# A change to a kernel

A Trainium2 kernel in raw Bass. Each change is traced through the code before it is run; then its result is given, and at the end why.

## The inputs

From the reference program:

~~~python
D_MODEL = 1024
BATCH = 1
SEQ = 2048
DEPTH = 1
DEC_BATCH = 8
DEC_SEQ = 4
PAST_LEN = 2048
PAGE_SIZE = 128
W_GROUP = D_MODEL // 4
D_MIX = 4 * W_GROUP
N_HEADS = 4
HEAD_DIM = W_GROUP // N_HEADS
N_IN_COLS = 9 * W_GROUP
CONV_A = 4
CONV_B = 3
RGLRU_C = 8.0
POOL_WINDOWS = (2, 4, 8, 16)
POOL_BUF = max(POOL_WINDOWS) - 1
POOL_GROUP = W_GROUP // len(POOL_WINDOWS)
D_FF = 4 * D_MODEL
Q_BLOCK = 128
SB_BIAS_INIT = -7.0
ALPHA = (2.0 * DEPTH) ** 0.25
BETA = (8.0 * DEPTH) ** -0.25
LN_EPS = 1e-5
kernel_name = "hybrid_parallel_heads_decode_step"
~~~

The reference program's inputs, by name, type and shape:

~~~text
x_prompt: float32 [1, 2048, 1024]
x_sample: float32 [8, 4, 1024]
cache_k: float32 [1, 160, 128, 4, 64]
cache_v: float32 [1, 160, 128, 4, 64]
state_rglru_h: float32 [1, 8, 256]
state_conv_a: float32 [1, 8, 3, 256]
state_conv_b: float32 [1, 8, 2, 256]
state_pool: float32 [1, 8, 15, 256]
page_table: int32 [8, 16]
ln_in_g: float32 [1024]
ln_in_b: float32 [1024]
w_in: float32 [1, 1024, 2304]
conv_a_w: float32 [1, 4, 256]
conv_a_b: float32 [1, 256]
lru_wa: float32 [1, 4, 64, 64]
lru_ba: float32 [1, 256]
lru_wx: float32 [1, 4, 64, 64]
lru_bx: float32 [1, 256]
lru_lambda: float32 [1, 256]
conv_b_w: float32 [1, 3, 256]
sb_bias: float32 [1, 4]
pool_w: float32 [1, 4, 64, 64]
pool_scale: float32 [1, 256]
w_out: float32 [1, 1024, 1024]
ln1_g: float32 [1, 1024]
ln1_b: float32 [1, 1024]
w_ff1: float32 [1, 1024, 4096]
w_ff2: float32 [1, 4096, 1024]
ln2_g: float32 [1, 1024]
ln2_b: float32 [1, 1024]
~~~

## The kernel

This version passes the check below. Parts that the changes do not touch are left out, as marked.

~~~python
from contextlib import ExitStack, contextmanager
import numpy as np
import concourse.bass as bass
from concourse import mybir
F32 = mybir.dt.float32
F32R = mybir.dt.float32r
I32 = mybir.dt.int32
ACT = mybir.ActivationFunctionType
ALU = mybir.AluOpType
P = 128
D = 1024
KT = D // P
SEQ = 2048
DECB, DECT = 8, 4
SMP = DECB * DECT
TOK = SEQ + SMP
BLK = 416
NB = TOK // BLK
ROW = 104
# ... lines 20 to 35 left out
HD = 64
NH = 4
PAGE = 128
NPG = 16
PAST = NPG * PAGE
RING = 4
# ... lines 42 to 44 left out
CHW = 512
# ... lines 46 to 48 left out
BUFA, BUFB, BUFP = 3, 2, 15
# ... lines 50 to 55 left out
PCW, PCB, PBA, PBX, PLAM, PBW, PSC, PINV, NPV = 0, 4, 5, 6, 7, 8, 11, 12, 13
# ... lines 57 to 101 left out
SETS = [(c, h, a) for c in range(CH) for h in range(NH) for a in range(c, -1, -1)]
N_SETS, N_UNITS = len(SETS), 4 * len(SETS)
FIRST = [SETS.index((c, h, c)) for c in range(CH) for h in range(NH)]
FINAL = [SETS.index((c, h, 0)) for c in range(CH) for h in range(NH)]
# ... lines 106 to 109 left out
for _b, _n in enumerate(SHARE):
# ... lines 111 to 118 left out
P_AT = {pb: j for j, pb in enumerate(P_STEPS)}
STG = 4
STORES = [16 * len(range(u, N_P, STG)) for u in range(STG)]
PORD = [(XA, 0), (GA, 0), (XA, 1), (GA, 1), (XB, 0), (GC, 0), (GB, 0), (XP, 0), (XB, 1), (GC, 1), (GB, 1), (XP, 1)] + [
    (g, c) for g in (K, V, Q) for c in (0, 1)]
# ... lines 124 to 130 stand in the diff
LASTW = SEQ - (NB - 1) * BLK
SUNITS = 2 * 4 * DECB
K_AT, V_AT = 10, 33
# ... lines 134 to 143 left out
def build(nc, x_all, w_all, pvec, lnp, rows2, gates_a, gates_x, poolw, sbh, sbr, masks, ident_d, ck, cv, ptab,
          st_h, st_a, st_b, st_p, y_out, kv_out, so_out):
    ctx = ExitStack()
    with ctx:
        def sb(name, shape, dt=F32, stack=ctx):
            return stack.enter_context(nc.sbuf_tensor(name, shape, dt))
# ... lines 150 to 154 left out
        PS = ctx.enter_context(nc.psum_tensor("PS", [P, 8, 512], F32))
# ... lines 156 to 159 left out
        pv = sb("pv", [P, 2, NPV])
        ln_gb = sb("ln_gb", [P, 4, KT])
        mask = sb("mask", [P, DECT + 32])
        hs = sb("hs", [P, 2, DECB])
        bias_h = sb("bias_h", [P, NH + 1])
        nbias_h = sb("nbias_h", [P, NH + 1])
# ... lines 166 to 169 left out
        rstd = sb("rstd", [P, 4])
        nmr = sb("nmr", [P, 4])
# ... lines 172 to 179 stand in the diff
        with ExitStack() as e1:
            xha = sb("x_hi", [P, NB - 1, KT, BLK], F32R, e1)
            xla = sb("x_lo", [P, NB - 1, KT, BLK], F32R, e1)
            stage = sb("stage", [P, STG, BLK], F32, e1)
            with ExitStack() as e:
# ... lines 185 to 189 left out
                    rows_a = sb("rows_a", [P, NR, D], F32, f)
                    xf = sb("x_full", [P, 4, BLK], F32, f)
# ... lines 192 to 198 stand in the diff
                    at = sb("a_t", [P, BLK], F32, f)
                    ah_ = sb("a_state", [P, 2, BLK], F32, f)
# ... lines 201 to 203 left out
                    bu = sb("b_u", [P, LASTW + BUFB + DECB * (BUFB + DECT)], F32, f)
                    bo = sb("b_out", [P, BLK], F32, f)
                    dx = sb("d_x", [P, 2, LASTW + BUFP + DECB * (BUFP + DECT)], F32, f)
                    d1 = sb("d_sum_a", [P, LASTW + BUFP + DECB * (BUFP + DECT)], F32, f)
                    d2 = sb("d_sum_b", [P, LASTW + BUFP + DECB * (BUFP + DECT)], F32, f)
                    d5 = sb("d_mean", [P, BLK], F32, f)
# ... lines 210 to 215 stand in the diff
            return xla[:, b, :, :] if b < NB - 1 else xlb[:, :, :]
        def x_rows(b):
# ... lines 218 to 222 left out
        with ExitStack() as e:
# ... lines 224 to 228 left out
            hl = sb("h_lo", [P, KT, BLK], F32R, e)
            acc = sb("mlp_sum", [P, KT, BLK], F32, e)
# ... lines 231 to 236 stand in the diff
                pg = sb("pages", [P, RING, 4 * 2 * P], F32, e3)
            with ExitStack() as e3:
                yin = sb("y_block", [P, KT, BLK], F32, e3)
                sb("behind_y", [P, NR * D - KT * BLK], F32, e3)
                with ExitStack() as e4:
                    kst = sb("k_rows", [P, CHW], F32, e4)
                    khl = sb("k_hi_lo", [P, 2, 2, CHW], F32R, e4)
                    vst = sb("v_rows", [HD, CHW], F32, e4)
                    vhl = sb("v_hi_lo", [P, 4, P], F32R, e4)
                    qst = sb("q_rows", [P, CHW], F32, e4)
# ... lines 247 to 251 left out
                    ytm = sb("y_low_part", [HD, CHW], F32, e4)
                    ych = sb("y_head", [HD, CHW], F32, e4)
                with ExitStack() as e4:
                    ghl = sb("pages_hi_lo", [P, 2, 2, 4 * 2 * P], F32R, e4)
                    sS = sb("s_sample", [P, PAST + SMP], F32, e4)
                    kqs = sb("qkv_sample", [P, 6, SMP], F32, e4)
# ... lines 258 to 262 left out
                    with ExitStack() as e5:
                        nS = sb("n_sample", [P, PAST + SMP + 1], F32, e5)
                        qw = sb("q_windows", [P, 2368], F32R, e5)
                        zS = sb("z_sample", [P, CHW], F32, e5)
                        zlow = sb("z_low_part", [P, CHW], F32, e5)
                    with ExitStack() as e5:
                        wsp = sb("wT_sample", [P, NPG, DECB, 32], F32R, e5)
# ... lines 270 to 284 left out
        s_act, s_dve, s_pool = sem("act_own"), sem("dve_own"), sem("pool_own")
# ... lines 286 to 290 left out
        s_axc, s_agp, s_agev, s_aact, s_amade = sem("a_conv_made"), sem("a_gates_done"), sem("a_gates_evacuated"), sem("a_act_done"), sem("ya_made")
        s_bmade = sem("yb_made")
        s_dmean, s_dgp, s_dev = sem("d_mean_made"), sem("d_product_done"), sem("yd_made")
# ... lines 294 to 297 left out
        s_pt = sem("page_table_in")
# ... lines 299 to 301 left out
        s_pg = [sem(f"pages_in{n}") for n in range(RING)]
# ... lines 303 to 324 left out
        def wait_apart(eng, sem, value):
            eng.wait_ge(sem, value)
            eng.nop(nofuse=True)
# ... lines 328 to 330 left out
            def up(self, ins):
                ins.then_inc(self.sem, 1)
                self.n += 1
            def sync(self):
                wait_apart(self.eng, self.sem, self.base + self.n)
            def op(self, ins):
                self.up(ins)
                self.sync()
# ... lines 339 to 348 left out
        def _(sp):
# ... lines 350 to 357 left out
            def load_rows(b):
                if b >= 2:
                    sp.wait_ge(s_bt, (b - 1) * KT)
                for j in range(NR):
                    at = b * BLK + j * ROW
                    sp.dma_start(x_rows(b)[0:ROW, j, :], x_all[at:at + ROW]).then_inc(s_xin[b % 2], 16)
# ... lines 364 to 381 left out
            const(pv[:, :, :], pvec)
            const(mask[:, :], masks)
            const(bias_h[:, 0:NH], sbh)
            const(bias_h[:, NH:NH + 1], sbr)
# ... lines 386 to 403 left out
            for c in range(2):
                for n, src in enumerate((gates_a, gates_x, poolw)):
                    for h in range(2):
                        const(gsel[HD * h:HD * h + HD, c, n, HD * h:HD * h + HD], src[2 * c + h])
            assert n_const[0] == CONST_ALL
            for j in range((NB - 1) * GRP, N_P):
                p, b = P_STEPS[j]
                store_stage(j)
                if b == NB - 1 and p < 2:
# ... lines 413 to 419 stand in the diff
                sp.wait_ge(m, 16 * NB * 2)
            def load_weights(n):
                sp.wait_ge(s_wl, n + (NC_IN - 1))
                sp.dma_start(raw[:, n % 2, :], w_all[tile_at(n)]).then_inc(s_raw[n % 2], 16)
            load_weights(2)
            load_weights(3)
# ... lines 426 to 431 stand in the diff
                if w:
                    sp.wait_ge(s_qlo, w)
                for half in range(2):
                    sp.dma_start(qst[HD * half:HD * half + HD, :], rows).then_inc(s_qin, 16)
            def load_k(v):
                c, h, a = SETS[v]
                rows = kv_out[h // 2, HD * (h % 2):HD * (h % 2) + HD, a * CHW:(a + 1) * CHW]
                if v:
                    sp.wait_ge(s_klo, v)
                for half in range(2):
                    sp.dma_start(kst[HD * half:HD * half + HD, :], rows).then_inc(s_kin2, 16)
            def load_v(v):
# ... lines 444 to 446 left out
                sp.dma_start(vst[:, :], kv_out[2 + h // 2, HD * (h % 2):HD * (h % 2) + HD, a * CHW:(a + 1) * CHW]).then_inc(s_vin2, 16)
            def attention(tau):
# ... lines 449 to 454 left out
                if tau % 4 == 3 and (tau - 7) // 4 in FINAL:
                    w = FINAL.index((tau - 7) // 4)
                    c, h = divmod(w, NH)
                    sp.wait_ge(s_yc, w + 1)
                    sp.dma_start(y_d[4 + h // 2, HD * (h % 2):HD * (h % 2) + HD, c * CHW:(c + 1) * CHW], ych[:, :]).then_inc(s_yc_st, 16)
            def cols(b):
                return slice(b * BLK, (b + 1) * BLK)
# ... lines 462 to 483 left out
            def sample_inputs():
                sp.wait_ge(s_yc_st, 16 * CH * NH)
                sp.wait_ge(s_pt, 16)
                for c in range(2):
                    for n, src in enumerate((proj_d[AT[Q, c]], kv_out[c], kv_out[2 + c])):
                        sp.dma_start(kqs[:, 2 * n + c, :], src[:, SEQ:TOK]).then_inc(s_kqs, 16)
            def sample_pages(u):
# ... lines 491 to 496 left out
                ids = [sp.value_load(ptb[0:1, b * NPG + c * 4 + g:b * NPG + c * 4 + g + 1], min_val=0, max_val=cv.shape[0] - 1)
                       for g in range(4)]
                if u >= RING:
                    sp.wait_ge(s_ktr if u - RING < 32 else s_glo, u - RING + 1)
                for g, page in enumerate(ids):
                    sp.dma_start(pg[:, u % RING, g * 2 * P:(g + 1) * 2 * P], src[bass.ds(page, 1)].rearrange("o p n -> p (o n)")).then_inc(
                        s_pg[u % RING], 16)
# ... lines 504 to 515 left out
            for n in range(N_STEPS):
# ... lines 517 to 532 left out
                if b == 3:
                    if r == 0:
                        sample_inputs()
                    if r == 9:
# ... lines 537 to 543 stand in the diff
                        for c in range(2):
                            sp.dma_start(y_d[4 + c, :, SEQ:TOK], ycs[:, c, :]).then_inc(s_yst, 16)
            for j in range(NR):
# ... lines 547 to 549 left out
        def _(pe):
# ... lines 551 to 581 left out
                    project(b * GRP + p)
            def a_gates(n):
                pe.wait_ge(s_axc, n + 1)
# ... lines 585 to 591 stand in the diff
                    pe.wait_ge(s_dev, n)
                pe.matmul(PS[:, 5, 0:BLK], gsel[:, n // NB, 2, :], d5[:, :], start=True, stop=True).then_inc(s_dgp, 1)
            pe.wait_ge(s_const, CONST_ALL)
# ... lines 595 to 602 stand in the diff
            pe.wait_ge(s_dev, 2 * NB)
            pe.wait_ge(s_sel, 1)
            def scores(t):
# ... lines 606 to 613 left out
                q = qs[:, (c * NH + h) % 2, i * P:(i + 1) * P]
# ... lines 615 to 627 left out
            def turn_v(v):
# ... lines 629 to 631 left out
                for j in range(4):
                    ins = pe.transpose(PS[:, 4, j * HD:(j + 1) * HD], vst[:, j * P:(j + 1) * P], ident[0:HD, 0:HD])
# ... lines 634 to 660 left out
            def sample_new():
# ... lines 662 to 667 left out
                pe.wait_ge(s_yc, CH * NH)
# ... lines 669 to 675 left out
            def sample_turn(u):
                pe.wait_ge(s_pg[u % RING], 64 * (u // RING + 1))
# ... lines 678 to 731 left out
            def sample(r):
                if r == K_AT - 1:
                    sample_new()
                for u in range(2 * (r - 1 - K_AT), 2 * (r - K_AT)):
                    if 0 <= u < 32:
                        sample_scores(u)
                for u in range(2 * (r - K_AT), 2 * (r - K_AT) + 2):
                    if 0 <= u < 32:
                        sample_turn(u)
                if 0 <= r - (K_AT + 19) < 4:
                    sample_w_turn(r - (K_AT + 19))
                for m in range(2 * (r - 1 - V_AT), 2 * (r - V_AT)):
                    if 0 <= m < 32:
                        sample_values(m)
                if r - V_AT >= 3 and (r - V_AT - 3) % 2 == 0 and (r - V_AT - 3) // 2 < DECB:
                    sample_pairs((r - V_AT - 3) // 2)
# ... lines 748 to 838 left out
        def _(act):
# ... lines 840 to 845 left out
            def norm(src, dst, j, col):
                act.activation(dst, src, ACT.Identity, bias=nmr[0:ROW, col:col + 1], scale=rstd[0:ROW, col:col + 1]).then_inc(s_nat, 1)
# ... lines 848 to 854 left out
            def block_back(b, ks):
                for k in ks:
                    if k % 2 == 0:
# ... lines 858 to 862 left out
                        act.activation(xf[:, k % 4, :], PS[:, 4 + k % 4, 0:BLK], ACT.Identity, bias=ln_gb[:, 1, k:k + 1],
# ... lines 864 to 897 left out
            def a_act(n):
                c, b = divmod(n, NB)
                if n:
                    act.wait_ge(s_amade, n)
                act.wait_ge(s_agp, 2 * n + 1)
                own.up(act.activation(ar[:, :], PS[:, 6, 0:BLK], ACT.Sigmoid, bias=pv[:, c, PBA:PBA + 1]))
                act.sem_inc(s_agev, 1)
                act.wait_ge(s_agp, 2 * n + 2)
                act.activation(ai[:, :], PS[:, 7, 0:BLK], ACT.Sigmoid, bias=pv[:, c, PBX:PBX + 1]).then_inc(s_agev, 1)
                own.sync()
                own.op(act.activation(ar[:, :], ar[:, :], ACT.Tanh, scale=lam[:, c, 7:8]))
                act.activation(aq[:, :], ar[:, :], ACT.Sqrt)
                act.wait_ge(s_ain[n % 2], A_IN[n])
                act.activation(ag[:, n % 2, :], ag[:, n % 2, :], ACT.Gelu_apprx_tanh).then_inc(s_aact, 1)
            def d_act(n):
                act.wait_ge(s_dgp, n + 1)
                if n:
                    act.wait_ge(s_mst[2], 16 * n)
                act.activation(d6[:, :], PS[:, 5, 0:BLK], ACT.Copy, bias=0.0, scale=pv[:, n // NB, PSC:PSC + 1]).then_inc(s_dev, 1)
            for j in range((NB - 1) * GRP, N_P):
# ... lines 918 to 927 left out
                    split_hi(p + 4)
                if b == NB - 1 and p >= GRP:
# ... lines 930 to 937 stand in the diff
                    act.wait_ge(s_z, 4 * FIRST[w - 1])
                act.activation(qs[:, w % 2, :], qst[:, :], ACT.Copy).then_inc(s_qhi, 1)
# ... lines 940 to 944 left out
            def round_v(v):
# ... lines 946 to 948 left out
                act.activation(vhl[:, :, 0:HD], PS[:, 4, 0:4 * HD].rearrange("p (j d) -> p j d", d=HD), ACT.Copy).then_inc(s_vhi, 1)
            def sigmoids(t):
# ... lines 951 to 955 left out
                act.activation(sP[:, t % 3, 0:w], PS[:, 6, 0:w], ACT.Sigmoid, scale=HD ** -0.5, bias=bias_h[:, h:h + 1])
# ... lines 957 to 959 left out
                act.activation(nP[:, t % 6, 0:w], PS[:, 6, 0:w], ACT.Sigmoid, scale=-HD ** -0.5, bias=nbias_h[:, h:h + 1]).then_inc(s_sn, 1)
# ... lines 961 to 968 left out
            def low_part(w):
# ... lines 970 to 972 left out
                act.activation(ytm[:, :], PS[HD:P, 3, :], ACT.Copy).then_inc(s_ylow, 1)
# ... lines 974 to 1042 left out
            def z_low(e):
# ... lines 1044 to 1049 left out
                half = e % 2
                w = SMP if e < 2 else CHW
                at_ = half * SMP if e < 2 else 0
                act.activation(zlow[HD * half:HD * half + HD, 0:w], PS[HD - HD * half:P - HD * half, 3, at_:at_ + w], ACT.Copy).then_inc(s_zlow, 1)
            def sample_sigmoids(c):
# ... lines 1055 to 1058 left out
                act.activation(nS[:, cols], zS[:, 0:w], ACT.Sigmoid, bias=nbias_h[:, NH:NH + 1], scale=-HD ** -0.5).then_inc(s_sns, 1)
            def pages_hi(u):
# ... lines 1061 to 1063 left out
                else:
                    act.wait_ge(s_pg[u % RING], 64 * (u // RING + 1))
# ... lines 1066 to 1081 left out
            def sample(r):
                if r == K_AT - 1:
                    act.wait_ge(s_vnt, 1)
                    act.activation(vnw[:, 0, :], PS[0:SMP, 4, 0:2 * P], ACT.Copy).then_inc(s_vnh, 1)
                    z_low(0)
                    z_low(1)
                if r == K_AT:
                    sample_sigmoids(-1)
                for u in range(2 * (r - K_AT), 2 * (r - K_AT) + 2):
                    if 0 <= u < 32:
                        pages_hi(u)
                if r - K_AT >= 2 and (r - K_AT - 2) % 2 == 0 and (r - K_AT - 2) // 2 < 8:
                    z_low(2 + (r - K_AT - 2) // 2)
                if r - K_AT >= 5 and (r - K_AT - 5) % 4 == 0 and (r - K_AT - 5) // 4 < 4:
                    sample_sigmoids((r - K_AT - 5) // 4)
                if 0 <= r - (K_AT + 19) < 4:
                    sample_w_hi(r - (K_AT + 19))
                for m in range(2 * (r - V_AT), 2 * (r - V_AT) + 2):
                    if 0 <= m < 32:
                        pages_hi(32 + m)
                if r - V_AT >= 2 and (r - V_AT - 2) % 2 == 0 and (r - V_AT - 2) // 2 < DECB:
                    sample_rows((r - V_AT - 2) // 2)
# ... lines 1104 to 1109 left out
            for n in range(N_STEPS + 1):
                b, r = divmod(n - KT, STEPS_B)
                if 0 <= b < NB - 1 and r == 56:
# ... lines 1113 to 1124 stand in the diff
                    norm1_back(0, range(KT))
                if b >= 0 and n < N_STEPS:
                    if b < NB - 1 and r == 55:
# ... lines 1128 to 1140 left out
        def _(dve):
            own = Tally(dve, s_dve)
            def split_lo(p):
                dve.wait_ge(s_wh, p + 1)
                dve.tensor_tensor(wp_lo(p), raw[:, p % 2, :], wp_hi(p).bitcast(F32), ALU.subtract).then_inc(s_wl, 1)
# ... lines 1146 to 1161 left out
            def block_nmr(b):
# ... lines 1163 to 1167 left out
                dve.scalar_tensor_tensor(out=nmr[0:ROW, :], in0=mv[0:ROW, :, 0], scalar=-1.0, in1=rstd[0:ROW, :], op0=ALU.mult,
                                         op1=ALU.mult).then_inc(s_nmr, 1)
            def block_back(b, ks):
                for k in ks:
                    if k % 2:
# ... lines 1173 to 1177 left out
                        dve.tensor_scalar(xf[:, k % 4, :], PS[:, 4 + k % 4, 0:BLK], ln_gb[:, 0, k:k + 1], ln_gb[:, 1, k:k + 1],
                                          ALU.mult, ALU.add).then_inc(s_xfd, 1)
                        for d in (k - 1, k):
                            dve.wait_ge(s_xh, b * KT + d + 1)
                            dve.tensor_tensor(x_lo(b)[:, d, :], xf[:, d % 4, :], x_hi(b)[:, d, :].bitcast(F32), ALU.subtract).then_inc(s_xl, 1)
            dve.memset(gsel[:, :, :, :], 0.0).then_inc(s_mzero, 1)
            dve.wait_ge(s_tri, 1)
            dve.tensor_copy(above[:, :], tri[:, :])
# ... lines 1186 to 1189 left out
            split_lo(0)
            split_lo(1)
            block_var(1)
            for b in range(NB):
# ... lines 1194 to 1197 left out
                if b == 0:
                    split_lo(2)
                    split_lo(3)
                if b + 2 < NB:
                    block_var(b + 2)
# ... lines 1203 to 1208 stand in the diff
            op(dve.tensor_scalar(nbias_h[:, :], bias_h[:, :], -1.0, None, ALU.mult))
            for b in range(DECB):
                ins = dve.tensor_copy(bmask[:, b, :], mask[:, 0:DECT])
            ins.then_inc(s_bm, 1)
            L = lambda n: lam[:, :, n]
            lamv = pv[:, :, PLAM]
            op(dve.tensor_scalar(L(4), lamv, -1.0, None, ALU.mult))
# ... lines 1216 to 1224 left out
            op(dve.tensor_tensor(L(5), L(5), L(3), ALU.mult))
            op(dve.tensor_tensor(L(5), L(5), L(6), ALU.add))
            op(dve.tensor_tensor(L(5), L(5), L(1), ALU.mult))
            op(dve.scalar_tensor_tensor(out=L(5), in0=L(4), scalar=0.0, in1=L(5), op0=ALU.max, op1=ALU.add))
            dve.tensor_scalar(L(7), L(5), RC / 2, None, ALU.mult).then_inc(s_lam, 1)
            def parts(b):
                return LASTW if b == NB - 1 else BLK
            def conv(dst, src, b, c, col, taps, halo, bias):
                n0 = parts(b)
                for j in range(taps):
                    pairs = [(dst[:, 0:n0], src[:, j:j + n0])]
                    if b == NB - 1:
                        pairs.append((dst[:, n0:BLK].rearrange("p (b t) -> p b t", b=DECB),
                                      ext_at(src, halo)[:, :, j:j + DECT]))
                    for d_, s_ in pairs:
                        if j == 0:
                            own.up(dve.tensor_scalar(d_, s_, pv[:, c, col:col + 1], bias, ALU.mult, ALU.add))
                        else:
                            own.up(dve.scalar_tensor_tensor(out=d_, in0=s_, scalar=pv[:, c, col + j:col + j + 1], in1=d_,
                                                            op0=ALU.mult, op1=ALU.add))
                    own.sync()
            def collect(c, at, src, halo):
                own.up(dve.tensor_copy(so[:, c, at:at + halo], src[:, LASTW:LASTW + halo]))
                own.up(dve.tensor_copy(so[:, c, at + halo:at + halo * (1 + DECB)].rearrange("p (b t) -> p b t", b=DECB),
                                       ext_at(src, halo)[:, :, DECT:]))
            def a_conv(n):
                c, b = divmod(n, NB)
                x = ax[:, n % 2, :]
# ... lines 1253 to 1261 stand in the diff
            def a_rest(n):
                c, b = divmod(n, NB)
                n0 = parts(b)
                h = ah_[:, n % 2, :]
                dve.wait_ge(s_aact, n + 1)
                if n:
# ... lines 1268 to 1274 stand in the diff
                first = ah_[:, (n + 1) % 2, BLK - 1:BLK] if b else 0.0
                own.up(dve.tensor_tensor_scan(h[:, 0:n0], ar[:, 0:n0], aq[:, 0:n0], first, ALU.mult, ALU.add))
                if b == NB - 1:
                    dve.wait_ge(s_hin, 32)
                    for d in range(DECB):
                        ts = slice(n0 + d * DECT, n0 + (d + 1) * DECT)
                        own.up(dve.tensor_tensor_scan(h[:, ts], ar[:, ts], aq[:, ts], hs[:, c, d:d + 1], ALU.mult, ALU.add))
                own.sync()
                if b == NB - 1:
                    own.up(dve.tensor_copy(so[:, c, SO_H:SO_H + 1], h[:, n0 - 1:n0]))
                    own.up(dve.tensor_copy(so[:, c, SO_H + 1:SO_H + 1 + DECB],
                                           h[:, n0:BLK].rearrange("p (b t) -> p b t", b=DECB)[:, :, DECT - 1]))
                dve.tensor_tensor(at[:, :], h[:, :], ag[:, n % 2, :], ALU.mult).then_inc(s_amade, 1)
            def b_mix(n):
# ... lines 1289 to 1294 left out
                own.up(dve.tensor_tensor(bu[:, first:BUFB + n0], bx[:, first:BUFB + n0], bc[:, first:BUFB + n0], ALU.mult))
                if b == NB - 1:
                    new = lambda t: t[:, BUFB + n0:BUFB + BLK].rearrange("p (b t) -> p b t", b=DECB)
                    own.up(dve.tensor_tensor(ext_at(bu, BUFB)[:, :, BUFB:], new(bx), new(bc), ALU.mult))
# ... lines 1299 to 1303 left out
                conv(bo, bu, b, c, PBW, 3, BUFB, 0.0)
                dve.tensor_tensor(bo[:, :], bo[:, :], bg[:, :], ALU.mult).then_inc(s_bmade, 1)
            def d_mix(n):
# ... lines 1307 to 1314 left out
                def wider(dst, src, half, rows):
                    a = 2 * half - 1
                    own.up(dve.tensor_tensor(dst[rows, a:BUFP + n0], src[rows, a:BUFP + n0],
                                             src[rows, a - half:BUFP + n0 - half], ALU.add))
                    if b == NB - 1:
                        d_, s_ = ext_at(dst, BUFP)[rows], ext_at(src, BUFP)[rows]
                        own.up(dve.tensor_tensor(d_[:, :, a:], s_[:, :, a:], s_[:, :, a - half:BUFP + DECT - half], ALU.add))
                    own.sync()
                every, low, high = slice(0, P), slice(0, HD), slice(HD, P)
# ... lines 1324 to 1332 left out
                for rows, t in ((low, d1), (high, d2)):
                    own.up(dve.scalar_tensor_tensor(out=d5[rows, 0:n0], in0=t[rows, BUFP:BUFP + n0], scalar=pv[rows, c, PINV:PINV + 1],
                                                    in1=x[rows, BUFP:BUFP + n0], op0=ALU.mult, op1=ALU.subtract))
                    if b == NB - 1:
                        own.up(dve.scalar_tensor_tensor(out=d5[rows, n0:BLK].rearrange("p (b t) -> p b t", b=DECB),
                                                        in0=ext_at(t, BUFP)[rows][:, :, BUFP:], scalar=pv[rows, c, PINV:PINV + 1],
                                                        in1=ext_at(x, BUFP)[rows][:, :, BUFP:], op0=ALU.mult, op1=ALU.subtract))
                own.sync()
                if b == 0:
                    for rows, t in ((low, d1), (high, d2)):
                        own.up(dve.tensor_tensor(d5[rows, 0:16], t[rows, BUFP:BUFP + 16], mask[rows, DECT + 16 * c:DECT + 16 * c + 16],
                                                 ALU.mult))
# ... lines 1345 to 1360 stand in the diff
                    d_mix(D_AT[j])
            split_lo(NC_IN + 1)
            dve.sem_inc(s_sodone, 1)
            def round_q(w):
                dve.wait_ge(s_qhi, w + 1)
                dve.tensor_tensor(qs[HD:P, w % 2, :], qst[HD:P, :], qs[HD:P, w % 2, :].bitcast(F32), ALU.subtract).then_inc(s_qlo, 1)
            def round_k(v):
                dve.wait_ge(s_khi, v + 1)
                dve.tensor_tensor(khl[:, v % 2, 1, :], kst[:, :], khl[:, v % 2, 0, :].bitcast(F32), ALU.subtract).then_inc(s_klo, 1)
            def round_v(v):
                dve.wait_ge(s_vhi, v + 1)
                dve.tensor_tensor(vhl[:, :, HD:P], PS[:, 4, 0:4 * HD].rearrange("p (j d) -> p j d", d=HD), vhl[:, :, 0:HD].bitcast(F32),
                                  ALU.subtract).then_inc(s_vlo, 1)
            def scan(t):
# ... lines 1375 to 1378 left out
                dve.tensor_tensor_scan(rev(n_t[:, 0:w]), rev(n_t[:, 0:w]), rev(n_t[:, 0:w]), n_t[:, w:w + 1], ALU.mult,
                                       ALU.bypass).then_inc(s_scan2, 1)
            def mult(t):
                v, i, w, top = unit(t)
                dve.wait_ge(s_scan2, t + 1)
                dve.tensor_tensor(sP[:, t % 3, 0:w], sP[:, t % 3, 0:w], nP[:, t % 6, 1:w + 1], ALU.mult).then_inc(s_w, 1)
            def round_w(t):
# ... lines 1386 to 1388 left out
                dve.tensor_tensor(wtl[:, 0:nj, i * P:(i + 1) * P], PS[:, 5 + 2 * (t % 2), 0:w].rearrange("p (j q) -> p j q", q=P),
                                  wth[:, 0:nj, i * P:(i + 1) * P].bitcast(F32), ALU.subtract).then_inc(s_wtl, 1)
            def head(w):
# ... lines 1392 to 1394 left out
                dve.tensor_tensor(ych[:, :], ytm[:, :], PS[0:HD, 3, :], ALU.add).then_inc(s_yc, 1)
            def attention(tau):
                if 1 <= tau < N_UNITS + 1:
                    mult(tau - 1)
# ... lines 1399 to 1408 left out
            def lo_ahead(n):
# ... lines 1410 to 1412 left out
                dve.tensor_tensor(w_lo(n), raw[:, n % 2, :], w_hi(n).bitcast(F32), ALU.subtract).then_inc(s_wl, 1)
# ... lines 1414 to 1429 left out
            def hidden_lo(n):
# ... lines 1431 to 1433 left out
                dve.tensor_tensor(hl[:, i, :], hf[:, f % 2, :], hh[:, i, :].bitcast(F32), ALU.subtract).then_inc(s_hl, 1)
            def split_y(b, g):
                k = KORD[2 * g]
                dve.wait_ge(s_yh, b * 4 + g + 1)
                dve.tensor_tensor(al[:, k:k + 2, :], yin[:, k:k + 2, :], ah[:, k:k + 2, :].bitcast(F32), ALU.subtract).then_inc(s_yl, 1)
# ... lines 1439 to 1451 left out
            def norm1_rows(b, js):
# ... lines 1453 to 1455 left out
                for j in js:
                    row_rstd(e + j)
                    dve.scalar_tensor_tensor(out=nmr[0:ROW, j:j + 1], in0=mv[0:ROW, j, 0:1], scalar=-1.0,
                                             in1=rstd[0:ROW, j:j + 1], op0=ALU.mult, op1=ALU.mult).then_inc(s_nmr, 1)
            def norm1_back(b, ks):
                for k in ks:
                    if k % 2:
                        dve.wait_ge(s_bt, (NB + b) * KT + k + 1)
                        dve.tensor_scalar(xr[:, k, :], PS[:, 4 + k % 4, 0:BLK], ln_gb[:, 2, k:k + 1], ln_gb[:, 3, k:k + 1],
                                          ALU.mult, ALU.add).then_inc(s_xfd, 1)
                for k in ks:
                    dve.wait_ge(s_xh, (NB + b) * KT + k + 1)
                    dve.tensor_tensor(al[:, k, :], xr[:, k, :], ah[:, k, :].bitcast(F32), ALU.subtract).then_inc(s_xl, 1)
            def norm2_row(b, j):
# ... lines 1470 to 1476 left out
                op(dve.scalar_tensor_tensor(out=row, in0=PS[0:ROW, bank:bank + 2, :].rearrange("p a b -> p (a b)"),
                                            scalar=mv[0:ROW, j, 0:1], in1=gb2[0:ROW, 0, :], op0=ALU.subtract, op1=ALU.mult))
                dve.scalar_tensor_tensor(out=row, in0=row, scalar=rstd[0:ROW, j:j + 1], in1=gb2[0:ROW, 1, :], op0=ALU.mult,
                                         op1=ALU.add).then_inc(s_row, 1)
# ... lines 1481 to 1494 stand in the diff
                dve.tensor_tensor(knw[:, 1, :, :], kqs[:, 2:4, :], knw[:, 0, :, :].bitcast(F32), ALU.subtract).then_inc(s_kn, 1)
                own.up(dve.tensor_tensor(sel[:, :], ident[0:32, 0:16], ident[0:32, 16:32], ALU.add))
            def v_new_lo():
                dve.wait_ge(s_vnh, 1)
                dve.tensor_tensor(vnw[:, 1, :], PS[0:SMP, 4, 0:2 * P], vnw[:, 0, :].bitcast(F32), ALU.subtract).then_inc(s_vnl, 1)
            def z_add(e):
                half = e % 2
                rows = slice(HD * half, HD * half + HD)
                w = SMP if e < 2 else CHW
                at_ = half * SMP if e < 2 else 0
                dve.wait_ge(s_zlow, e + 1)
                if e >= 2 and half == 0:
                    dve.wait_ge(s_sns, e // 2)
                dve.tensor_tensor(zS[rows, 0:w], zlow[rows, 0:w], PS[rows, 3, at_:at_ + w], ALU.add).then_inc(s_zadd, 1)
            def pages_lo(u):
                dve.wait_ge(s_ghi, u + 1)
                src = PS[:, 4 + 2 * (u % 2):6 + 2 * (u % 2), :].rearrange("p a b -> p (a b)") if u < 32 else pg[:, u % RING, :]
                dve.tensor_tensor(ghl[:, u % 2, 1, :], src, ghl[:, u % 2, 0, :].bitcast(F32), ALU.subtract).then_inc(s_glo, 1)
            def sample_scan(k):
                dve.wait_ge(s_sns, 5)
                first, last = (3 - k) * CHW, (4 - k) * CHW if k else PAST + SMP
                if k == 0:
                    new = slice(PAST, PAST + SMP)
# ... lines 1518 to 1520 left out
                    own.up(dve.tensor_tensor(sS[:, new], sS[:, new], bm, ALU.mult))
                    op(dve.scalar_tensor_tensor(out=nS[:, new], in0=nS[:, new], scalar=-1.0, in1=bm, op0=ALU.add, op1=ALU.mult))
                    op(dve.tensor_scalar(nS[:, new], nS[:, new], 1.0, None, ALU.add))
                piece = nS[:, first:last]
                op(dve.tensor_tensor_scan(rev(piece), rev(piece), rev(piece), nS[:, last:last + 1], ALU.mult, ALU.bypass))
                dve.tensor_tensor(sS[:, first:last], sS[:, first:last], nS[:, first + 1:last + 1], ALU.mult).then_inc(s_ws, 1)
            def sample_w_lo(k):
                dve.wait_ge(s_wsh, k + 1)
                if k == 0:
                    own.up(dve.tensor_tensor(wnw[:, :, 16:32], PS[0:SMP, 5, 0:P].rearrange("p (b r) -> p b r", r=16),
                                             wnw[:, :, 0:16].bitcast(F32), ALU.subtract))
                t = 4 * (3 - k)
                dve.tensor_tensor(wsp[:, t:t + 4, :, 16:32], PS[:, 4 + 2 * (k % 2), :].rearrange("p (j b r) -> p j b r", b=DECB, r=16),
                                  wsp[:, t:t + 4, :, 0:16].bitcast(F32), ALU.subtract).then_inc(s_wsl, 1)
            def sample_result():
                dve.wait_ge(s_ysel, DECB)
                for h in range(NH):
                    rows = slice(HD * (h % 2), HD * (h % 2) + HD)
                    src = PS[rows, 5, 64 * (h // 2):64 * (h // 2) + DECB * 8].rearrange("p (b s) -> p b s", s=8)
# ... lines 1540 to 1546 stand in the diff
                    z_add(0)
                    z_add(1)
                for u in range(2 * (r - K_AT), 2 * (r - K_AT) + 2):
                    if 0 <= u < 32:
                        pages_lo(u)
                if r - K_AT >= 2 and (r - K_AT - 2) % 2 == 0 and (r - K_AT - 2) // 2 < 8:
                    z_add(2 + (r - K_AT - 2) // 2)
                if 0 <= r - (K_AT + 18) < 4:
                    sample_scan(r - (K_AT + 18))
                if 0 <= r - (K_AT + 19) < 4:
                    sample_w_lo(r - (K_AT + 19))
                for m in range(2 * (r - V_AT), 2 * (r - V_AT) + 2):
                    if 0 <= m < 32:
                        pages_lo(32 + m)
                if r == V_AT + 18:
                    sample_result()
# ... lines 1563 to 1570 left out
            for n in range(N_STEPS + 1):
# ... lines 1572 to 1575 left out
                if n and step_at(n - 1)[0] != "up":
                    result(n - 1)
                if 1 <= tau < N_UNITS + 1:
# ... lines 1579 to 1590 stand in the diff
                    norm1_back(0, range(KT))
                if b >= 0 and n < N_STEPS:
                    if b < NB - 1 and r == 55:
# ... lines 1594 to 1606 left out
        def _(pool):
            own = Tally(pool, s_pool)
            own.op(pool.memset(tri[:, :], 0.0))
            pool.affine_select(out=tri[:, :], in_=tri[:, :], compare_op=ALU.is_gt, fill=FAR, base=0, pattern=[[-1, P]],
# ... lines 1611 to 1613 left out
            pool.affine_select(out=rows16, in_=rows16, compare_op=ALU.is_ge, fill=0.0, base=0, pattern=[[-16, DECB], [0, DECT]],
                               channel_multiplier=1).then_inc(s_bm, 1)
            pool.wait_ge(s_bm, 2)
            pool.affine_select(out=rows16, in_=rows16, compare_op=ALU.is_ge, fill=0.0, base=15, pattern=[[16, DECB], [0, DECT]],
# ... lines 1618 to 1627 left out
            def span(b, halo):
                return slice(b * BLK - (halo if b else 0), min((b + 1) * BLK, SEQ))
# ... lines 1630 to 1632 left out
            def a_load(n):
                c, b = divmod(n, NB)
                x = ax[:, n % 2, :]
                if n >= 2:
                    pool.wait_ge(s_amade, n - 1)
                stored(XA, c, b)
                stored(GA, c, b)
                with_halo(x, XA, c, b, BUFA, s_ain[n % 2])
                pool.dma_start(ag[:, n % 2, :], proj_d[AT[GA, c], :, b * BLK:(b + 1) * BLK]).then_inc(s_ain[n % 2], 16)
                if b == NB - 1:
                    pool.dma_start(ext_at(x, BUFA)[:, :, BUFA:], new_of(proj_d[AT[XA, c]])).then_inc(s_ain[n % 2], 16)
                    pool.dma_start(ext_at(x, BUFA)[:, :, 0:BUFA], st_a[c]).then_inc(s_ain[n % 2], 16)
            def b_load(n):
# ... lines 1646 to 1648 left out
                lo = b * BLK - (BUFB if b else 0)
                for g, dst in ((XB, bx), (GC, bc)):
                    stored(g, c, b)
                    pool.dma_start(dst[:, 0 if b else BUFB:BUFB + BLK], proj_d[AT[g, c], :, lo:(b + 1) * BLK]).then_inc(s_bin, 16)
# ... lines 1653 to 1665 left out
                    pool.dma_start(ext_at(x, BUFP)[:, :, 0:BUFP], st_p[c]).then_inc(s_din[n % 2], 16)
            def put(row, n, src, made, which):
                c, b = divmod(n, NB)
# ... lines 1669 to 1680 stand in the diff
                    a_load(A_AT[j + 2])
                if j + 2 in B_AT:
                    b_load(B_AT[j + 2])
                if j + 2 in D_AT:
                    d_load(D_AT[j + 2])
# ... lines 1686 to 1697 left out
def _tiles(w, rows, cols):
    a = w.reshape(rows, KT, P, cols, P)
    return a.transpose(3, 0, 2, 1, 4).reshape(cols * rows, P, KT * P)
# ... lines 1701 to 1703 left out
def kernel(**inputs):
# ... lines 1705 to 1713 left out
    per_channel = [f["conv_a_w"][0].T, f["conv_a_b"][0][:, None], f["lru_ba"][0][:, None], f["lru_bx"][0][:, None],
                   f["lru_lambda"][0][:, None], f["conv_b_w"][0].T, f["pool_scale"][0][:, None],
                   np.repeat(np.float32(1.0) / np.array(WINDOWS, np.float32), HD)[:, None]]
# ... lines 1717 to 1748 left out
    def sample(a):
        return np.ascontiguousarray(a[SEQ:].reshape(1, DECB, DECT, NH, HD))
# ... lines 1751 to 1760 left out
~~~

## The check

Each version is built for the chip and then run in the instruction-level simulator with its race detector on. The run must end, and the outputs must be finite and agree with the reference within bounds. A version can fail by a data race, a semaphore race, a deadlock, NaN or inf, wrong values, a read of memory that it has not written, or a refusal by the build. The simulator fills memory that was never written with NaN and refuses most reads of bytes that still belong to an earlier tile.

## Change 1, to the kernel above

~~~diff
--- before.py
+++ after.py
@@ -124,7 +124,7 @@
 P_OF = {gc: p for p, gc in enumerate(PORD)}
 A_AT = {21 + 3 * n: n for n in range(2 * NB)}
 B_AT = {j: n for n, j in enumerate((37, 40, 43, 46, 49, 57, 59, 61, 63, 65))}
-D_AT = {j: n for n, j in enumerate((51, 52, 53, 54, 55, 62, 64, 66, 68, 70))}
+D_AT = {j: n for n, j in enumerate((52, 54, 56, 58, 60, 64, 66, 68, 70, 72))}
 A_IN = [16 * (2 * (n // 2 + 1) + 2 * len([m for m in range(n % 2, n + 1, 2) if m % NB == NB - 1])) for n in range(2 * NB)]
 B_IN = [16 * (3 * (n + 1) + (n + 1) // NB) for n in range(2 * NB)]
 D_IN = [16 * (n // 2 + 1 + 2 * len([m for m in range(n % 2, n + 1, 2) if m % NB == NB - 1])) for n in range(2 * NB)]
@@ -172,8 +172,6 @@
         gsel = sb("gsel", [P, 2, 3, P])
         lam = sb("lam", [P, 2, 8])
         so = sb("so", [P, 2, SO_N])
-        ptb = sb("ptb", [1, DECB * NPG], I32)
-        tri = sb("tri", [P, P])
         above = sb("above_diagonal", [P, P], F32R)
         ident_r = sb("ident_r", [P, P], F32R)
         bmask = sb("bmask", [P, DECB, DECT])
@@ -192,7 +190,7 @@
                 with ExitStack() as f:
                     ax = sb("a_x", [P, 2, LASTW + BUFA + DECB * (BUFA + DECT)], F32, f)
                     ag = sb("a_gate", [P, 2, BLK], F32, f)
-                    axc = sb("a_conv", [P, BLK], F32, f)
+                    axc = sb("a_conv", [P, 2, BLK], F32, f)
                     ar = sb("a_r", [P, BLK], F32, f)
                     ai = sb("a_i", [P, BLK], F32, f)
                     aq = sb("a_root", [P, BLK], F32, f)
@@ -210,6 +208,7 @@
                     d6 = sb("d_out", [P, BLK], F32, f)
             with ExitStack() as e:
                 rows_b = sb("rows_b", [P, NR, D], F32, e)
+                tri = sb("tri", [P, P], F32, e)
         def x_hi(b):
             return xha[:, b, :, :] if b < NB - 1 else xhb[:, :, :]
         def x_lo(b):
@@ -231,6 +230,7 @@
             xr = sb("x_residual", [P, KT, BLK], F32, e)
             hf = sb("h_full", [P, 2, BLK], F32, e)
             gb2 = sb("gb2", [P, 2, D], F32, e)
+            ptb = sb("ptb", [1, DECB * NPG], I32, e)
             with ExitStack() as e3:
                 nat3 = sb("nat3", [P, NR, D], F32, e3)
             with ExitStack() as e3:
@@ -413,7 +413,6 @@
                     load_raw(p + 6)
                 if b == NB - 1 and p >= GRP and p + 4 < NC_IN + 2:
                     load_raw(p + 4)
-            sp.dma_start(ptb[:, :], ptab).then_inc(s_pt, 16)
             for u in range(STG):
                 sp.wait_ge(s_stg[u], STORES[u])
             for m in s_t1st:
@@ -426,6 +425,7 @@
             for m in s_mst:
                 sp.wait_ge(m, 16 * 2 * NB)
             sp.wait_ge(s_so, 16)
+            sp.dma_start(ptb[:, :], ptab).then_inc(s_pt, 16)
             def load_q(w):
                 c, h = divmod(w, NH)
                 rows = proj_d[AT[Q, h // 2], HD * (h % 2):HD * (h % 2) + HD, c * CHW:(c + 1) * CHW]
@@ -537,7 +537,7 @@
                         for u in range(RING):
                             sample_pages(u)
                     for u in range(RING, SUNITS):
-                        if r == (K_AT + 1 + (u - RING) // 2 if u < 32 + RING else V_AT + 1 + (u - 36) // 2):
+                        if r == (K_AT + (u - RING) // 2 if u < 32 + RING else V_AT + (u - 36) // 2):
                             sample_pages(u)
                     if r == 51:
                         sp.wait_ge(s_yse, 4)
@@ -585,7 +585,7 @@
                 for what in (0, 1):
                     if n:
                         pe.wait_ge(s_agev, 2 * n - 1 + what)
-                    pe.matmul(PS[:, 6 + what, 0:BLK], gsel[:, n // NB, what, :], axc[:, :], start=True, stop=True).then_inc(s_agp, 1)
+                    pe.matmul(PS[:, 6 + what, 0:BLK], gsel[:, n // NB, what, :], axc[:, n % 2, :], start=True, stop=True).then_inc(s_agp, 1)
             def d_product(n):
                 pe.wait_ge(s_dmean, n + 1)
                 if n:
@@ -595,8 +595,8 @@
             for j in range(NB * GRP, N_P):
                 if j - 1 in A_AT:
                     a_gates(A_AT[j - 1])
-                if j - 1 in D_AT:
-                    d_product(D_AT[j - 1])
+                if j - 2 in D_AT:
+                    d_product(D_AT[j - 2])
                 project(j)
             pe.wait_ge(s_ev1, N_P)
             pe.wait_ge(s_agev, 4 * NB)
@@ -930,8 +930,8 @@
                     split_hi(p + 2)
                 if j in A_AT:
                     a_act(A_AT[j])
-                if j in D_AT:
-                    d_act(D_AT[j])
+                if j - 1 in D_AT:
+                    d_act(D_AT[j - 1])
             def round_q(w):
                 act.wait_ge(s_qin, 32 * (w + 1))
                 if w >= 2:
@@ -1113,12 +1113,12 @@
                     split_y(b + 1, 3)
                 if n and step_at(n - 1)[0] == "up":
                     hidden(n - 1)
+                if b == 3:
+                    sample(r)
                 hi_ahead(n + 2)
                 if n in SLOT_AT:
                     attention(SLOT_AT[n])
                 b, r = divmod(n - KT, STEPS_B)
-                if b == 3:
-                    sample(r)
                 if n == KT:
                     norm1_rows(0, (0, 1))
                     norm1_rows(0, (2, 3))
@@ -1203,6 +1203,8 @@
             def op(ins):
                 own.up(ins)
                 own.sync()
+            split_lo(4)
+            split_lo(5)
             dve.wait_ge(s_const, CONST_ALL)
             for m in s_t1st:
                 dve.wait_ge(m, 16 * NB * 2)
@@ -1253,9 +1255,9 @@
                 dve.wait_ge(s_ain[n % 2], A_IN[n])
                 if b == 0:
                     op(dve.memset(x[:, 0:BUFA], 0.0))
-                if n:
-                    dve.wait_ge(s_agp, 2 * n)
-                conv(axc, x, b, c, PCW, 4, BUFA, pv[:, c, PCB:PCB + 1])
+                if n >= 2:
+                    dve.wait_ge(s_agp, 2 * n - 2)
+                conv(axc[:, n % 2, :], x, b, c, PCW, 4, BUFA, pv[:, c, PCB:PCB + 1])
                 if b == NB - 1:
                     collect(c, SO_A, x, BUFA)
                 dve.sem_inc(s_axc, 1)
@@ -1268,7 +1270,7 @@
                     dve.wait_ge(s_mst[0], 16 * n)
                 op(dve.tensor_scalar(at[:, :], ar[:, :], 1.0, None, ALU.add))
                 op(dve.reciprocal(at[:, :], at[:, :]))
-                own.up(dve.tensor_tensor(ai[:, :], ai[:, :], axc[:, :], ALU.mult))
+                own.up(dve.tensor_tensor(ai[:, :], ai[:, :], axc[:, n % 2, :], ALU.mult))
                 own.up(dve.tensor_scalar(ar[:, :], at[:, :], 2.0, -1.0, ALU.mult, ALU.add))
                 op(dve.scalar_tensor_tensor(out=aq[:, :], in0=aq[:, :], scalar=2.0, in1=at[:, :], op0=ALU.mult, op1=ALU.mult))
                 op(dve.tensor_tensor(aq[:, :], aq[:, :], ai[:, :], ALU.mult))
@@ -1345,16 +1347,14 @@
                     own.sync()
                     op(dve.tensor_tensor(d5[:, 0:16], d5[:, 0:16], x[:, BUFP:BUFP + 16], ALU.subtract))
                 dve.sem_inc(s_dmean, 1)
-            split_lo(4)
-            split_lo(5)
             for j in range(NB * GRP + 1, N_P):
                 p, b = P_STEPS[j - 1]
+                if b == NB - 1:
+                    split_lo(p + 2)
                 if j in A_AT:
                     a_conv(A_AT[j])
-                if j - 2 in A_AT:
-                    a_rest(A_AT[j - 2])
-                if b == NB - 1:
-                    split_lo(p + 2)
+                if j - 3 in A_AT:
+                    a_rest(A_AT[j - 3])
                 if j in B_AT:
                     b_mix(B_AT[j])
                 if j in D_AT:
@@ -1481,14 +1481,20 @@
             def sample_new():
                 dve.wait_ge(s_kqs, 96)
                 op(dve.memset(qw[:, :].bitcast(F32), 0.0))
+                def window(half, h, part):
+                    rows = slice(HD * (h % 2), HD * (h % 2) + HD)
+                    a = (2 * 4 * half + h // 2) * P + h * DECT + HD * (half ^ part)
+                    return qw[rows, a:a + 4 * 272].rearrange("p (b s) -> p b s", s=272)[:, :, 0:DECT]
+                def q_rows(half, h):
+                    rows = slice(HD * (h % 2), HD * (h % 2) + HD)
+                    return kqs[rows, h // 2, 16 * half:16 * half + 16].rearrange("p (b t) -> p b t", b=4)
                 for half in range(2):
                     for h in range(NH):
-                        rows = slice(HD * (h % 2), HD * (h % 2) + HD)
-                        q = kqs[rows, h // 2, 16 * half:16 * half + 16].rearrange("p (b t) -> p b t", b=4)
-                        hi, lo = ((2 * 4 * half + h // 2) * P + h * DECT + HD * (half ^ part) for part in range(2))
-                        win = lambda a: qw[rows, a:a + 4 * 272].rearrange("p (b s) -> p b s", s=272)[:, :, 0:DECT]
-                        op(dve.tensor_copy(win(hi), q))
-                        own.up(dve.tensor_tensor(win(lo), q, win(hi).bitcast(F32), ALU.subtract))
+                        own.up(dve.tensor_copy(window(half, h, 0), q_rows(half, h)))
+                own.sync()
+                for half in range(2):
+                    for h in range(NH):
+                        own.up(dve.tensor_tensor(window(half, h, 1), q_rows(half, h), window(half, h, 0).bitcast(F32), ALU.subtract))
                 own.sync()
                 dve.sem_inc(s_qw, 1)
                 op(dve.tensor_copy(knw[:, 0, :, :], kqs[:, 2:4, :]))
@@ -1540,7 +1546,7 @@
                     src = src[:, :, DECT * (h % 2):DECT * (h % 2) + DECT]
                     dve.tensor_copy(ycs[rows, h // 2, :].rearrange("p (b t) -> p b t", b=DECB), src).then_inc(s_yse, 1)
             def sample(r):
-                if r == K_AT - 2:
+                if r == K_AT - 3:
                     sample_new()
                 if r == K_AT - 1:
                     v_new_lo()
@@ -1579,12 +1585,12 @@
                     scan(tau - 1)
                 if n and step_at(n - 1)[0] == "up":
                     hidden_lo(n - 1)
+                if b == 3:
+                    sample(r)
                 lo_ahead(n + 2)
                 if tau >= 0:
                     attention(tau)
                 b, r = divmod(n - KT, STEPS_B)
-                if b == 3:
-                    sample(r)
                 if n == KT:
                     norm1_rows(0, (0, 1))
                     norm1_rows(0, (2, 3))
@@ -1669,12 +1675,12 @@
                 pool.wait_ge(made, n + 1)
                 pool.dma_start(y_d[row + c, :, b * BLK:(b + 1) * BLK], src).then_inc(s_mst[which], 16)
             for j in range(NB * GRP, N_P):
-                if j - 3 in A_AT:
-                    put(0, A_AT[j - 3], at[:, :], s_amade, 0)
+                if j - 4 in A_AT:
+                    put(0, A_AT[j - 4], at[:, :], s_amade, 0)
                 if j - 1 in B_AT:
                     put(2, B_AT[j - 1], bo[:, :], s_bmade, 1)
-                if j - 2 in D_AT:
-                    put(6, D_AT[j - 2], d6[:, :], s_dev, 2)
+                if j - 3 in D_AT:
+                    put(6, D_AT[j - 3], d6[:, :], s_dev, 2)
                 if j == NB * GRP:
                     a_load(0)
                 if j + 2 in A_AT and A_AT[j + 2]:
~~~

### Trace

1. Hunks in order.
 - `D_AT` moves to 52..60 and 64..72, step 2.
 - `ptb` and `tri` leave the outer scope: `tri` goes behind `rows_b`, `ptb` behind `gb2`.
 - `axc` gets two slots.
 - The `ptab` DMA moves after the `s_mst` and `s_so` waits.
 - `sample_pages(u)`, u>=4, moves one r earlier.
 - `d_product`, `d_act` and the d `put` move one step later relative to `D_AT`; `a_rest` and the a `put` also move one later.
 - `sample(r)` goes ahead of `hi_ahead`/`lo_ahead` and `attention`.
 - `split_lo(4)`, `split_lo(5)` move ahead of the constants; the loop's `split_lo(p + 2)` moves ahead of `a_conv`.
 - `sample_new` on DVE moves to r=7, with its q windows written in two passes.

2. `axc` slots. `a_conv(n)` writes slot n%2 after `dve.wait_ge(s_agp, 2 * n - 2)`. Each `a_gates` adds 2, so at n=2 the value 2 means both matmuls of n=0 are done; at n=9 the value 16 covers n=7. The other reader is `a_rest(n-2)`, at DVE step A(n-2)+3 = A(n-1), earlier in the stream and followed by its own syncs. Does the conv accept the slice? `dst[:, 0:n0]` on a [P, 416] view is well formed. PE and `a_rest` use the same n%2. Closed.

3. A chain, A(n)=21+3n. At step A(n), DVE runs `a_conv(n)`, then `a_rest(n-1)`. `a_act(n)` at ACT step A(n) waits `s_amade` n, supplied by that `a_rest(n-1)`. This in turn needs `s_aact` n from ACT step A(n)-3. `put(n-1)` is at Pool step A(n)+1, and `a_rest(n)` waits `s_mst[0]` 16n at DVE step A(n)+3. `a_load(n)` at Pool step A(n)-2 waits `s_amade` n-1, made at DVE step A(n)-3. First trip: conv 21, rest 24, put 25. Last: conv 48, rest 51, put 52. Each of these waits points backward or to an earlier place in the same step. No cycle.

4. D chain. For n=0: `d_mix` at 52, PE product at 54 before `project(54)`, ACT at 53, put at Pool 55. ACT step 53 waiting for the PE product at 54 resembles `a_act`, which waits for PE step A+1: PE reaches that point once `project(53)` is issued. `d_product(n)` waits `s_dev` n, given at ACT step D(n-1)+1, which is behind. `d_act(n)` waits 16n on `s_mst[2]`, from Pool step D(n-1)+3 = D(n)+1 for step 2. That Pool step asks only for DVE steps up to its own number and earlier ACT steps. The last put is at 75, inside the loop's range. The visible chain is acyclic.

5. `split_lo(p + 2)` first in a DVE step. It uses P_STEPS[j-1], so it needs ACT's `split_hi(p + 2)` of step j-1, printed ahead of `a_act` there. ACT step j-2's `a_act` needs DVE step j-2. Closed.

6. `split_lo(4)` before `s_const` and the `lam` work. It waits `s_wh` 5, supplied by ACT `split_hi(p + 4)` in the loop starting at (NB-1)*GRP. Does ACT wait, before that point, for `s_lam` or another product of the moved-over DVE lines? The printed `a_act` reads `lam[:, c, 7:8]` with no `s_lam` wait of its own, so an `s_lam` wait likely stands in lines left out. If it preceded the loop, DVE and ACT would block each other; the printed lines show no such wait. SP's constants depend on the earlier `s_mzero`, not on this split. Not proven, but no printed cycle.

7. `tri`. Pool writes it at the start; DVE reads it once, `dve.tensor_copy(above[:, :], tri[:, :])`, before the first `split_lo`. It sits at 16384..16896 from the base of its scope, just after `rows_b` (4*1024*4). That scope overlays the preceding `e`, whose first members are left out. `rows_b` holds blocks 1 and 3, so its overlay must be something idle that long; the last block's `xhb`/`xlb`, 13312 bytes each, would fit and would cover 16896 as well. They would be written by `block_back` of the last block, far after the read. Plausible, with no printed conflict.

8. `ptb`. It now overlays first-phase memory. The DMA issues after all `s_stg` stores (every projection evacuated, so PE is finished with x), all three `s_mst`, and `s_so`, which follows the mixers' output. Later buffers in that scope are allocated behind it, not over it. `sample_inputs` waits `s_pt` 16 before any `value_load`. Closed.

9. Earlier page loads. At r=10, u=4,5 wait `s_ktr` 1 and 2, which PE makes at its own r=10 from pages 0 and 1, loaded at r=9. A middle trip, r=20: u=24 waits for turn 20, PE r=20. u=35 is at r=25 and waits turn 31, also r=25. u=36 is at r=33 and waits `s_glo` 33, DVE r=33 from page 32. u=63 is at 46 and waits `pages_lo(59)`, r=46. SP therefore waits on the consumer of the same step, whose pages were requested two steps before. Weights for the step are requested ahead of it; PE at step n uses tiles prepared at n-2. No loop.

10. `sample` before `lo_ahead`. DVE's `pages_lo` in step n depends on ACT and PE of the same r, and PE step n does not need tile n+2. `hidden` and `hidden_lo` remain before `sample`. On ACT `b, r` are set at the top of the loop; on DVE that assignment would be in lines 1572 to 1575, left out. The norm work already followed `sample`. `attention` is finished by then, since `sample_inputs` waits `s_yc_st` for every head.

11. `sample_new` at r=7 waits `s_kqs` 96, loaded after all heads are stored. Are the overlaid attention buffers then free? Yes, through `s_yc_st`. The windows: half 0 ends at 816+128+12+64+4 = 1024, half 1 starts at 1024, and the largest end is below 2368. High windows never touch low ones, and `own.sync()` separates the copies from the subtractions. Operands share start quadrants, so the Trainium skill's VectorE hang over differing input quadrants does not arise. Closed.

12. Space: `axc` adds 1664 bytes, while 1024 leave the outer scope; the total cannot be formed. Growth is small.

13. Forecast. The riskiest new access is DVE's write into the second `axc` slot, closed by `dve.wait_ge(s_agp, 2 * n - 2)` and the order of `a_rest(n-2)`. The residual doubts are the unseen `s_lam` wait of step 6 (a deadlock) and the overlay under `tri`. Nothing printed fails, so a pass is expected.

Verdict before the run: it passes the check (chance of passing: 75 in 100).

### Result

The version failed with a data race.

~~~text
PsumBankConflict: PSUM bank conflict (core 0): PE WRITE(PS) and the earlier Activation READ(PS) both use PSUM bank 6, partitions 0-31, and nothing orders them: the earlier instruction is Activation instruction #116 and engine PE is only synchronized with Activation instructions through #115.
Prior Instruction I-21204 : ACT Activation wait:S[a_gates_done]>=1 out=[dt.float32@a_r_set:[[416, 128], [1, 416]]] in=[dt.float32@PS_set+3072:[[4096, 128], [1, 416]], dt.float32@pv_set+5:[[26, 128], [1, 1]], 1, 0] func=ActivationFunctionType.Sigmoid  update:S[act_own]++1
Current Instruction I-6010 :  PE Matmult wait:S[a_gates_evacuated]>=1 out=[dt.float32@PS_set+3072:[[4096, 128], [1, 416]]] in=[dt.float32@a_conv_set+416:[[832, 128], [1, 416]], dt.float32@gsel_set:[[768, 128], [1, 128]]] start_tensor_calc=True stop_tensor_calc=True tile_size=(128, 128) tile_position=(0, 0)  update:S[a_gates_done]++1
~~~

## Trying a fix

PE's matmul of `a_gates(1)`, `what` 0, which reads `a_conv` at 416, overwrites bank 6 after `s_agev` >= 2*1-1 = 1. Activation #116 is the first Sigmoid of `a_act(0)`. That Sigmoid raises only `s_act`; the 1 comes from the separate `act.sem_inc(s_agev, 1)`, which does not wait for it to complete. Before the change, `a_rest(0)` ran at DVE step 23, waited `s_aact` 1 and preceded `a_conv(1)` at 24, so `s_axc` 2 carried the order to PE. The line `if j - 3 in A_AT:` puts `a_rest(0)` behind `a_conv(1)`. `s_agev` itself must now prove completion. A sync before the increment supplies that for every n and keeps the later `a_rest`. Bank 7's increment is already attached to its activation.

~~~diff
--- before.py
+++ after.py
@@ -901,5 +901,5 @@
                     act.wait_ge(s_amade, n)
                 act.wait_ge(s_agp, 2 * n + 1)
-                own.up(act.activation(ar[:, :], PS[:, 6, 0:BLK], ACT.Sigmoid, bias=pv[:, c, PBA:PBA + 1]))
+                own.op(act.activation(ar[:, :], PS[:, 6, 0:BLK], ACT.Sigmoid, bias=pv[:, c, PBA:PBA + 1]))
                 act.sem_inc(s_agev, 1)
                 act.wait_ge(s_agp, 2 * n + 2)
~~~

`own.op` waits for the Sigmoid's `s_act` increment before `act.sem_inc(s_agev, 1)`, so PE's wait for 2n-1 now covers the bank 6 read. The wait depends only on an activation already issued, so it adds no cycle; the later `own.sync()` stays valid, and no count or space changes. The remaining risk is a later fault hidden by this stop, in the moved mixer D, `ptb` or sample steps, whose printed waits appear closed. Chance of passing: 77 in 100.

The patched version passed the check.

The pass confirms that `s_agev` now proves the bank 6 read finished; the moved D, `ptb` and sample hunks were not tested alone, and the patched version was not run on a chip. It cures the fault but gives up the second Sigmoid's issue before the first completes. "must now prove completion" is too strong: running `a_rest` before `a_conv` in the same DVE step would also restore the order, losing the convolution's lead.

## Why change 1 failed

The deciding rule, from the PSUM page of the Trainium skill, is that a semaphore operation runs on the sequencer, which waits only for earlier instructions to be dispatched, not completed. Before the change, `dve.wait_ge(s_aact, n + 1)` in `a_rest` followed ACT's `own.sync()` and preceded the next `a_conv`, which protected the bank. A chip has the same unguarded hazard; whether the timings ever overlap was not run.

The trace in hindsight. Step 3 stopped short. It recorded that "at step A(n), DVE runs `a_conv(n)`, then `a_rest(n-1)`", but tested that order only for cycles, not for an ordering that the old sequence had supplied. Step 2 checked SBUF reuse of `axc` and left out the PSUM banks that the same matmuls overwrite.

Asking what the matmul with n=1, `what` 0 waits for, and which instruction raises that count, would have exposed the bare `act.sem_inc(s_agev, 1)` ahead of `own.sync()`.

Step 13 then ranked the `axc` slot as the riskiest access, although the matmul into bank 6 was the one with no completion behind it. Its sentence "Nothing printed fails" is false, since the bare increment, PE's wait and the moved `a_rest` are all printed. Step 9 also generalizes wrongly, without bearing on this fault: pages requested "two steps before" holds for its middle trip, but pages 0 and 1 are requested one step before their turn and page 32 nine steps before its use. Its doubts over `s_lam` and the `tri` overlay are not what the run reported, and the patched version passed with both hunks in place.

To carry over. When double-buffering or a reordering lets a producer run ahead of the previous consumer, recheck every other buffer or PSUM bank that the old order protected, and treat a bare `sem_inc` after a compute instruction, with no wait for its completion and no explicit drain in between, as no proof that the instruction has finished.
